# A change to a kernel

A Trainium2 kernel in Tile. Each change is traced through the code before it is run; then its result is given, and at the end why.

## The inputs

From the reference program:

~~~python
D_MODEL = 2048
BATCH = 1
SEQ = 256
DEPTH = 1
D_CONV = D_MODEL // 2
CONV_GROUPS = 16
CONV_WIDTH = 3
D_ATTN = D_MODEL - D_CONV
N_HEADS = 8
HEAD_DIM = D_ATTN // N_HEADS
D_MIX = D_CONV + D_ATTN
D_IN = 4 * D_CONV + 4 * D_ATTN
MOBA_BLOCK = 256
MOBA_TOPK = 3
Q_CHUNK = 64
EPS = 1e-6
kernel_name = "hymba_conv_moba_hybrid"
_drawn_inputs = setup_inputs
def setup_inputs(seed: int = 0) -> dict:
    key = jax.random.key(seed)
    ks = jax.random.split(key, 9)
    x = jax.random.normal(ks[0], (BATCH, SEQ, D_MODEL), jnp.float32)
    norm_gain = 1.0 + 0.1 * jax.random.normal(ks[1], (DEPTH, D_MODEL), jnp.float32)
    w_in = jax.random.normal(ks[2], (DEPTH, D_MODEL, D_IN), jnp.float32) * D_MODEL ** -0.5
    conv_w = jax.random.normal(ks[3], (DEPTH, CONV_WIDTH, D_CONV), jnp.float32) * CONV_WIDTH ** -0.5
    q_norm_gain = 1.0 + 0.1 * jax.random.normal(ks[4], (DEPTH, HEAD_DIM), jnp.float32)
    k_norm_gain = 1.0 + 0.1 * jax.random.normal(ks[5], (DEPTH, HEAD_DIM), jnp.float32)
    conv_out_gain = 1.0 + 0.1 * jax.random.normal(ks[6], (DEPTH, D_CONV), jnp.float32)
    attn_out_gain = 1.0 + 0.1 * jax.random.normal(ks[7], (DEPTH, D_ATTN), jnp.float32)
    w_out = jax.random.normal(ks[8], (DEPTH, D_MIX, D_MODEL), jnp.float32) * D_MIX ** -0.5
    return {"x": x, "norm_gain": norm_gain, "w_in": w_in, "conv_w": conv_w,
            "q_norm_gain": q_norm_gain, "k_norm_gain": k_norm_gain,
            "conv_out_gain": conv_out_gain, "attn_out_gain": attn_out_gain, "w_out": w_out}
def setup_inputs(seed=0):
    import zlib
    import numpy as np
    out = dict(_drawn_inputs(seed))
    spreads = {}
    factors = {}
    for name, (base, spread) in spreads.items():
        noise = np.random.default_rng([zlib.crc32(name.encode()), seed]).standard_normal(out[name].shape)
        drawn = base * np.exp(spread * noise) if base else spread * noise
        out[name] = __import__('jax').numpy.asarray(drawn.astype(out[name].dtype))
    for name, factor in factors.items():
        out[name] = (out[name] * factor).astype(out[name].dtype)
    return out
~~~

## The kernel

This version passes the check below.

~~~python
from contextlib import ExitStack
import numpy as np
import concourse.bass as bass
import concourse.tile as tile
from concourse import mybir
from concourse._compat import with_exitstack
from concourse.masks import make_identity
F32 = mybir.dt.float32
FR = mybir.dt.float32r
BF16 = mybir.dt.bfloat16
AF = mybir.ActivationFunctionType
OP = mybir.AluOpType
AX = mybir.AxisListType
P = 128
SEQ = 256
NT = SEQ // P
DM = 2048
KT = DM // P
DG = 1024
CW = 512
HD = 128
NH = DG // HD
HPC = CW // HD
PK = 2
EPS = 1e-6
MASKED = -3.0e38
ORDER = (("q", 0, 8), ("k", 0, 10), ("v", 0, 12), ("q", 1, 9), ("k", 1, 11), ("v", 1, 13),
         ("za", 0, 14), ("za", 1, 15),
         ("h", 0, 0), ("c", 0, 4), ("b", 0, 2), ("z", 0, 6),
         ("h", 1, 1), ("c", 1, 5), ("b", 1, 3), ("z", 1, 7))
G_IN, G_Q, G_K, G_C, G_A = 0, 16, 17, 18, 26
NPAR = 34
LEAD = 3
NWARM = 8
@with_exitstack
def hybrid_layer(ctx: ExitStack, tc: tile.TileContext, xT, x, w_in, w_out, par, conv_w, out):
    nc = tc.nc
    cst = ctx.enter_context(tc.tile_pool(name="cst", bufs=1))
    wp = ctx.enter_context(tc.tile_pool(name="wp", bufs=LEAD + 2))
    tp = ctx.enter_context(tc.tile_pool(name="tp", bufs=1))
    ps = ctx.enter_context(tc.tile_pool(name="ps", bufs=4, space=bass.MemoryType.PSUM))
    ctx.enter_context(tc.manual_schedule())
    def t2k(shape=(P, CW)):
        return tp.tile(list(shape), F32, name="t2k", bufs=14)
    def aux():
        return ps.tile([P, CW], F32, name="aux")
    prm = cst.tile([P, NPAR], F32, name="prm")
    warm = cst.tile([P, CW], BF16, name="warm")
    nc.vector.memset(warm, 0.0)
    a = aux()
    for i in range(NWARM):
        nc.tensor.matmul(a, warm[:, :P], warm, start=i == 0, stop=i == NWARM - 1)
    spark = cst.tile([P, 1], F32, name="spark")
    nc.scalar.activation(spark, warm[:, :1], AF.Copy)
    neg_half = cst.tile([P, NT * HPC], F32, name="neg_half")
    nc.gpsimd.memset(neg_half, -0.5)
    ident = cst.tile([P, P], F32, name="ident")
    make_identity(nc, ident)
    msk = cst.tile([P, 3, P], F32, name="msk")
    nc.gpsimd.memset(msk, 0.0)
    for b in (0, 2):
        nc.gpsimd.affine_select(out=msk[:, b], in_=msk[:, b], compare_op=OP.is_ge, fill=MASKED, base=0,
                                pattern=[[-1, P]], channel_multiplier=1)
    todo = {}
    def at(slot, f, *args):
        todo.setdefault(slot, []).append((f, args))
    def rsqrt_mean(dst, ssq, n, count):
        ms = tp.tile([P, NT * HPC], F32, name="ms", bufs=4)
        nc.vector.tensor_scalar(ms[:, :n], ssq, 1.0 / count, EPS, op0=OP.mult, op1=OP.add)
        nc.gpsimd.tensor_tensor(dst, ms[:, :n], neg_half[:, :n], op=OP.pow)
    def sum_squares(dst, src):
        junk = tp.tile([P, CW], BF16, name="junk", bufs=2)
        nc.scalar.activation(junk, src, AF.Square, accum_out=dst)
    xh = cst.tile([P, KT, SEQ], FR, name="xh")
    xl = cst.tile([P, KT, SEQ], FR, name="xl")
    x_raw = {}
    def load_xT(k, n):
        if k % PK == 0:
            x_raw[k // PK] = t2k((P, PK, SEQ))
        nc.sync.dma_start(x_raw[k // PK][:, k % PK:k % PK + n], xT[:, k:k + n])
        if k == 0:
            nc.sync.dma_start(prm, par)
    def split_x(k):
        src, g = x_raw[k // PK][:, k % PK], prm[:, G_IN + k:G_IN + k + 1]
        nc.scalar.activation(xh[:, k], src, AF.Copy, scale=g)
        nc.vector.scalar_tensor_tensor(xl[:, k], src, g, xh[:, k].bitcast(F32), op0=OP.mult, op1=OP.subtract)
    rx = cst.tile([P, NT], F32, name="rx")
    ssq_x = cst.tile([P, NT, DM // CW], F32, name="ssq_x")
    def load_x(n, t):
        r = t2k()
        nc.sync.dma_start(r, x[t * P:(t + 1) * P, n * CW:(n + 1) * CW])
        return r
    def x_squares(n, t, r):
        sum_squares(ssq_x[:, t, n:n + 1], r)
    def group_rms(r, ssq, n):
        tot = tp.tile([P, NT], F32, name="tot", bufs=2)
        nc.vector.tensor_reduce(tot, ssq, axis=AX.X, op=OP.add)
        rsqrt_mean(r, tot, NT, n)
    qkT, v_sb, o_sb, sq, ssq_h, r_h, qn = {}, {}, {}, {}, {}, {}, {}
    den = cst.tile([P, NT, NH], F32, name="den")
    rden = cst.tile([P, NT, NH], F32, name="rden")
    scale = HD ** -0.5
    def head_squares(key, t, acc):
        sq[key, t] = tp.tile([P, HPC, HD], F32, name="sq", bufs=2)
        nc.scalar.activation(sq[key, t], acc, AF.Square)
    def head_rms(key):
        ssq_h[key] = tp.tile([P, NT, HPC], F32, name="ssq", bufs=2)
        for t in range(NT):
            nc.vector.tensor_reduce(ssq_h[key][:, t], sq.pop((key, t)), axis=AX.X, op=OP.add)
            nc.vector.tensor_scalar(ssq_h[key][:, t], ssq_h[key][:, t], rx[:, t:t + 1], rx[:, t:t + 1],
                                    op0=OP.mult, op1=OP.mult)
        r_h[key] = tp.tile([P, NT, HPC], F32, name="r", bufs=2)
        rsqrt_mean(r_h[key].rearrange("p t h -> p (t h)"), ssq_h[key].rearrange("p t h -> p (t h)"), NT * HPC, HD)
    def head_norm(key, t, acc):
        f = tp.tile([P, HPC], F32, name="f", bufs=2)
        nc.vector.tensor_scalar(f, r_h[key][:, t], rx[:, t:t + 1], None, op0=OP.mult)
        qn[key, t] = t2k((P, HPC, HD))
        nc.vector.tensor_mul(qn[key, t], acc.rearrange("p (h d) -> p h d", h=HPC),
                             f[:, :, None].to_broadcast([P, HPC, HD]))
    def head_transposes(key, t, col):
        a = aux()
        for i in range(HPC):
            nc.tensor.transpose(a[:, i * P:(i + 1) * P], qn[key, t][:, i], ident)
        if t == 0:
            qkT[key] = tp.tile([P, HPC, SEQ], F32, name="qkT", bufs=4)
        return a
    def head_transposed(key, t, col, a):
        nc.scalar.activation(qkT[key][:, :, t * P:(t + 1) * P], a.rearrange("d (h t) -> d h t", h=HPC), AF.Copy,
                             scale=prm[:, col:col + 1])
    def then(slot, f, g, *args):
        r = f(*args)
        at(slot, g, *args, r)
    sc, mx, pr, pT = {}, {}, {}, {}
    def scores(h):
        c, i = divmod(h, HPC)
        q, k = qkT["q", c], qkT["k", c]
        a = sc[h] = aux()
        nc.tensor.matmul(a[:, :P], q[:, i, :P], k[:, i, :P], start=True, stop=True)
        nc.tensor.matmul(a[:, P:3 * P], q[:, i, P:], k[:, i, :], start=True, stop=True)
    parts = ((0, slice(0, P)), (1, slice(P, 3 * P)))
    def mask(h):
        s = pr[h] = tp.tile([P, 3 * P], F32, name="s", bufs=3)
        mx[h] = tp.tile([P, NT], F32, name="mx", bufs=2)
        m = msk.rearrange("p b k -> p (b k)")
        for t, sl in parts:
            nc.vector.tensor_tensor_reduce(out=s[:, sl], in0=sc[h][:, sl], in1=m[:, sl], scale=-scale, scalar=3.0e38,
                                           op0=OP.add, op1=OP.min, accum_out=mx[h][:, t:t + 1])
    def exponent(h):
        p = tp.tile([P, 3 * P], F32, name="p", bufs=3)
        for t, sl in parts:
            nc.scalar.activation(p[:, sl], pr[h][:, sl], AF.Exp, scale=-1.0, bias=mx[h][:, t:t + 1],
                                 accum_out=den[:, t, h:h + 1])
        pr[h] = p
    def p_transposes(h):
        nc.vector.reciprocal(rden[:, :, h], den[:, :, h])
        a = pT[h] = aux()
        for b in range(3):
            nc.tensor.transpose(a[:, b * P:(b + 1) * P], pr[h][:, b * P:(b + 1) * P], ident)
    def p_transposed(h):
        a, pT[h] = pT[h], tp.tile([P, 3 * P], F32, name="pT", bufs=2)
        nc.scalar.activation(pT[h], a[:, :3 * P], AF.Copy)
    def attend(h):
        c, i = divmod(h, HPC)
        a = sc[h] = aux()
        v0, v1 = (v_sb[c, t][:, i * HD:(i + 1) * HD] for t in range(NT))
        nc.tensor.matmul(a[:, :HD], pT[h][:, :P], v0, start=True, stop=True)
        nc.tensor.matmul(a[:, HD:2 * HD], pT[h][:, P:2 * P], v0, start=True, stop=False)
        nc.tensor.matmul(a[:, HD:2 * HD], pT[h][:, 2 * P:], v1, start=False, stop=True)
    def attended(h):
        c, i = divmod(h, HPC)
        if i == 0:
            for t in range(NT):
                o_sb[c, t] = t2k((P, HPC, HD))
        for t in range(NT):
            nc.scalar.activation(o_sb[c, t][:, i], sc[h][:, t * HD:(t + 1) * HD], AF.Copy, scale=rden[:, t, h:h + 1])
    yh = cst.tile([P, KT, SEQ], FR, name="yh")
    yl = cst.tile([P, KT, SEQ], FR, name="yl")
    ssq_a = cst.tile([P, NT, 2], F32, name="ssq_a")
    ssq_c = cst.tile([P, NT, 2], F32, name="ssq_c")
    r_a = cst.tile([P, NT], F32, name="r_a")
    r_c = cst.tile([P, NT], F32, name="r_c")
    ys = {}
    def y_gate(key, r, t, o, z):
        y = ys[key, t] = t2k()
        nc.vector.scalar_tensor_tensor(y, o, r[:, t:t + 1], z, op0=OP.mult, op1=OP.mult)
    def y_transposes(key, b, kt, col):
        a = aux()
        for j in range(2):
            for t in range(NT):
                nc.tensor.transpose(a[:, (j * NT + t) * P:(j * NT + t + 1) * P],
                                    ys[key, t][:, (b + j) * P:(b + j + 1) * P], ident)
        return a
    def y_transposed(key, b, kt, col, a):
        for j in range(2):
            src, g = a[:, j * SEQ:(j + 1) * SEQ], prm[:, col + j:col + j + 1]
            nc.scalar.activation(yh[:, kt + j], src, AF.Copy, scale=g)
            nc.vector.scalar_tensor_tensor(yl[:, kt + j], src, g, yh[:, kt + j].bitcast(F32),
                                           op0=OP.mult, op1=OP.subtract)
    def y_out(slot, key, kt, col):
        for b in (0, 2):
            at(slot + b // 2, then, slot + b // 2 + 1, y_transposes, y_transposed, key, b, kt + b, col + b)
    def flat(o):
        return o.rearrange("p h d -> p (h d)")
    h_sb, u_sb, cv, yc, z_sb, cw, sh = {}, {}, {}, {}, {}, {}, {}
    def conv_weights(c):
        cw[c] = tp.tile([P, 3, CW], F32, name="cw", bufs=1)
        nc.gpsimd.dma_start(cw[c], conv_w[:, c * CW:(c + 1) * CW].partition_broadcast(P))
    def shift(c):
        for s in (1, 2):
            for t in range(NT):
                sh[c, s, t] = t2k()
            nc.vector.memset(sh[c, s, 0][:s], 0.0)
            nc.gpsimd.dma_start(sh[c, s, 1][:s], u_sb[c, 0][P - s:])
            for t in range(NT):
                nc.gpsimd.dma_start(sh[c, s, t][s:112 + s], u_sb[c, t][:112])
                nc.gpsimd.dma_start(sh[c, s, t][112 + s:], u_sb[c, t][112:P - s])
    def conv_now(c, t):
        cv[c, t] = t2k()
        nc.vector.tensor_mul(cv[c, t], u_sb[c, t], cw[c][:, 2])
    def conv_tap(c, t, s):
        nc.vector.tensor_mul(sh[c, s, t], sh[c, s, t], cw[c][:, 2 - s])
        nc.vector.tensor_add(cv[c, t], cv[c, t], sh[c, s, t])
    def scaled(dst, key, c, t, acc, func, tag="t2k"):
        d = dst[key] = t2k() if tag == "t2k" else tp.tile([P, CW], F32, name=tag, bufs=4)
        nc.scalar.activation(d, acc, func, scale=rx[:, t:t + 1])
    def gated(dst, c, t, acc, other):
        d = dst[c, t] = t2k()
        nc.vector.scalar_tensor_tensor(d, acc, rx[:, t:t + 1], other[c, t], op0=OP.mult, op1=OP.mult)
    def finish(name, c, accs, e):
        T = range(NT)
        if name in ("q", "k"):
            key, col = (name, c), G_Q if name == "q" else G_K
            for t in T:
                at(e + 1, head_squares, key, t, accs[t])
                at(e + 4 + t, head_norm, key, t, accs[t])
                at(e + 6 + t, then, e + 7 + t, head_transposes, head_transposed, key, t, col)
            at(e + 2, head_rms, key)
        elif name == "v":
            for t in T:
                at(e + 1, scaled, v_sb, (c, t), c, t, accs[t], AF.Copy, "v")
            for i in range(HPC):
                h, b = c * HPC + i, e + 2 + 2 * i
                for d, f in enumerate((scores, mask, exponent, p_transposes, p_transposed, attend, attended)):
                    at(b + d, f, h)
        elif name == "h":
            for t in T:
                at(e + 1, scaled, h_sb, (c, t), c, t, accs[t], AF.Copy)
        elif name == "za":
            for t in T:
                at(e + 1, scaled, z_sb, ("a", c, t), c, t, accs[t], AF.Silu)
        elif name == "z":
            for t in T:
                at(e + 1, scaled, z_sb, ("c", c, t), c, t, accs[t], AF.Silu)
                at(e + 2, lambda c=c, t=t: y_gate(("c", c), r_c, t, yc[c, t], z_sb["c", c, t])) if c else None
        elif name == "c":
            for t in T:
                at(e + 1, gated, u_sb, c, t, accs[t], h_sb)
                at(e + 2, conv_now, c, t)
                for s in (1, 2):
                    at(e + 3 + 2 * t + s, conv_tap, c, t, s)
            at(e + 2, shift, c)
        elif name == "b":
            for t in T:
                at(e + 1, gated, yc, c, t, accs[t], cv)
                at(e + 2, lambda c=c, t=t: sum_squares(ssq_c[:, t, c:c + 1], yc[c, t]))
    ends = {(name, c): (n + 1) * (KT // PK) - 1 for n, (name, c, _) in enumerate(ORDER)}
    half = KT // 2
    attn_ks, conv_ks = list(range(half, KT, PK)), list(range(0, half, PK))
    pieces = [(w_in[col], "x", n, k) for n, (_, _, col) in enumerate(ORDER) for k in range(0, KT, PK)]
    for n, ks in ((0, attn_ks), (1, attn_ks), (0, conv_ks), (1, conv_ks), (2, attn_ks + conv_ks),
                  (3, attn_ks + conv_ks)):
        pieces += [(w_out[n], "y", n, k) for k in ks]
    NX = len(ORDER) * (KT // PK)
    raws, ws = {}, {}
    def load(j):
        if j < len(pieces):
            src, _, _, k = pieces[j]
            raw = raws[j] = wp.tile([P, PK, CW], F32, name="raw")
            if j < SINGLE:
                for i in range(PK):
                    nc.sync.dma_start(raw[:, i:i + 1], src[:, k + i:k + i + 1])
                    load_xT(k + i, 1)
                return
            if j < KT // PK:
                load_xT(k, PK)
            nc.sync.dma_start(raw, src[:, k:k + PK])
    def split(j):
        if j < len(pieces):
            raw = raws.pop(j)
            wh = wp.tile([P, PK, CW], FR, name="wh")
            wl = wp.tile([P, PK, CW], FR, name="wl")
            ws[j] = (wh, wl)
            for i in range(PK):
                if j < SINGLE:
                    nc.scalar.activation(wh[:, i], raw[:, i], AF.Copy)
                    nc.vector.tensor_tensor(wl[:, i], raw[:, i], wh[:, i].bitcast(F32), op=OP.subtract)
                if j < KT // PK:
                    split_x(j * PK + i)
            if j >= SINGLE:
                nc.scalar.activation(wh, raw, AF.Copy)
                nc.vector.tensor_tensor(wl, raw, wh.bitcast(F32), op=OP.subtract)
    def products(accs, ah, al, k, w, i, first, last, toks=range(NT)):
        wh, wl = w
        for t in toks:
            sh, sl = (a[:, k, t * P:(t + 1) * P] for a in (ah, al))
            nc.tensor.matmul(accs[t], sh, wh[:, i], start=first, stop=False)
            nc.tensor.matmul(accs[t], sh, wl[:, i], start=False, stop=False)
            nc.tensor.matmul(accs[t], sl, wh[:, i], start=False, stop=last)
    res = {}
    def load_res(n):
        for t in range(NT):
            res[n, t] = load_x(n, t)
    def store(n, t, acc, eng):
        r = res[n, t]
        nc.vector.tensor_add(r, acc, r)
        eng.dma_start(out[t * P:(t + 1) * P, n * CW:(n + 1) * CW], r)
    LOADS = LEAD + 3
    SINGLE = 4
    for n in range(DM // CW):
        for t in range(NT):
            at(n + 1, then, n + 4, load_x, x_squares, n, t)
    at(8, group_rms, rx, ssq_x, DM)
    e = ends["za", 1]
    for c in range(2):
        for t in range(NT):
            at(max(ends["v", 1] + 18, e + 1), lambda c=c, t=t: sum_squares(ssq_a[:, t, c:c + 1], flat(o_sb[c, t])))
            at(e + 6 + c, lambda c=c, t=t: y_gate(("a", c), r_a, t, flat(o_sb[c, t]), z_sb["a", c, t]))
        y_out(e + 8 + 2 * c, ("a", c), half + c * HPC, G_A + c * HPC)
    at(e + 4, group_rms, r_a, ssq_a, DG)
    e = ends["b", 1]
    at(e + 3, group_rms, r_c, ssq_c, DG)
    for t in range(NT):
        at(e + 5, lambda t=t: y_gate(("c", 0), r_c, t, yc[0, t], z_sb["c", 0, t]))
    y_out(e + 6, ("c", 0), 0, G_C)
    y_out(ends["z", 1] + 3, ("c", 1), HPC, G_C + HPC)
    for j in range(LOADS):
        load(j)
    for j in range(LEAD):
        split(j)
    accs = {}
    for j, (_, what, n, k) in enumerate(pieces):
        load(j + LOADS)
        split(j + LEAD)
        key = what, n
        if key not in accs:
            accs[key] = [ps.tile([P, CW], F32, name="acc") for _ in range(NT)]
            if what == "y":
                at(j + 1, load_res, n)
        ah, al = (xh, xl) if what == "x" else (yh, yl)
        first, last = (0, KT - 1) if what == "x" else (half, half - 1)
        w, end = ws.pop(j), k + PK - 1 == last
        if j == len(pieces) - 1:
            for t in range(NT):
                for i in range(PK):
                    products(accs[key], ah, al, k + i, w, i, False, k + i == last, [t])
                store(n, t, accs[key][t], nc.sync)
        else:
            for i in range(PK):
                products(accs[key], ah, al, k + i, w, i, k + i == first, k + i == last)
            if end and what == "x":
                finish(*ORDER[n][:2], accs[key], j)
            elif end:
                for t in range(NT):
                    at(j + 1, store, n, t, accs[key][t], nc.gpsimd)
        if what == "x" and k == 0 and ORDER[n][0] == "h":
            at(j, conv_weights, ORDER[n][1])
        for f, args in todo.pop(j, ()):
            f(*args)
    assert not todo, sorted(todo)
def kernel(**inputs):
    import concourse.bacc as bacc
    from concourse.bass_utils import run_bass_kernel_spmd
    a = {n: np.asarray(v) for n, v in inputs.items()}
    x = np.ascontiguousarray(a["x"][0])
    def columns(w):
        return np.ascontiguousarray(w.reshape(KT, P, -1, CW).transpose(2, 1, 0, 3))
    def by_partition(v):
        return v.reshape(-1, P).T
    par = np.ascontiguousarray(np.concatenate(
        [by_partition(a[n][0]) for n in ("norm_gain", "q_norm_gain", "k_norm_gain", "conv_out_gain", "attn_out_gain")],
        axis=1))
    arrays = {
        "xT": np.ascontiguousarray(x.reshape(SEQ, KT, P).transpose(2, 1, 0)),
        "x": x,
        "w_in": columns(a["w_in"][0]),
        "w_out": columns(a["w_out"][0]),
        "par": par,
        "conv_w": np.ascontiguousarray(a["conv_w"][0]),
    }
    nc = bacc.Bacc("TRN2", target_bir_lowering=False, num_devices=1)
    args = [nc.dram_tensor(f"in_{n}_dram", v.shape, mybir.dt.from_np(v.dtype), kind="ExternalInput").ap()
            for n, v in arrays.items()]
    o = nc.dram_tensor("out_dram", (SEQ, DM), F32, kind="ExternalOutput").ap()
    with tile.TileContext(nc) as tc:
        hybrid_layer(tc, *args, o)
    r = run_bass_kernel_spmd(nc, [{f"in_{n}_dram": v for n, v in arrays.items()}], core_ids=[0])
    return r.results[0]["out_dram"].reshape(1, SEQ, DM)
~~~

## The check

Each version is built for the chip and then run in the instruction-level simulator with its race detector on. The run must end, and the outputs must be finite and agree with the reference within bounds. A version can fail by a data race, a semaphore race, a deadlock, NaN or inf, wrong values, a read of memory that it has not written, or a refusal by the build. The simulator fills memory that was never written with NaN and refuses most reads of bytes that still belong to an earlier tile. Tile gives a tile its slot at its first write; tiles of one tag take their slots in the order in which the code first writes them, while other ready work may be reordered; a deadlock over slots is found when the kernel is built.

## Change 1, to the kernel above

~~~diff
--- before.py
+++ after.py
@@ -21,29 +21,32 @@
 HD = 128
 NH = DG // HD
 HPC = CW // HD
-PK = 2
+GW = 2 * P
+NG = DG // GW
+GPT = GW // P
 EPS = 1e-6
 MASKED = -3.0e38
-ORDER = (("q", 0, 8), ("k", 0, 10), ("v", 0, 12), ("q", 1, 9), ("k", 1, 11), ("v", 1, 13),
-         ("za", 0, 14), ("za", 1, 15),
-         ("h", 0, 0), ("c", 0, 4), ("b", 0, 2), ("z", 0, 6),
-         ("h", 1, 1), ("c", 1, 5), ("b", 1, 3), ("z", 1, 7))
-G_IN, G_Q, G_K, G_C, G_A = 0, 16, 17, 18, 26
-NPAR = 34
+A_ORDER = [(name, c) for c in range(DG // CW) for name in "qkv"]
+B_ORDER = [("a", g) for g in range(NG)] + [(name, g) for g in range(NG) for name in "hcbz"]
+FIRST = {name: n * DG for n, name in enumerate("hbczqkva")}
+G_IN, G_Q, G_K, G_C, G_A, C_W = 0, 16, 17, 18, 26, 34
+NPAR = C_W + 3 * DG // P
 LEAD = 3
+LOADS = LEAD + 3
+SINGLE = 4
 NWARM = 8
 @with_exitstack
-def hybrid_layer(ctx: ExitStack, tc: tile.TileContext, xT, x, w_in, w_out, par, conv_w, out):
+def hybrid_layer(ctx: ExitStack, tc: tile.TileContext, xT, x, w_a, w_b, w_out, par, out):
     nc = tc.nc
     cst = ctx.enter_context(tc.tile_pool(name="cst", bufs=1))
     wp = ctx.enter_context(tc.tile_pool(name="wp", bufs=LEAD + 2))
     tp = ctx.enter_context(tc.tile_pool(name="tp", bufs=1))
-    ps = ctx.enter_context(tc.tile_pool(name="ps", bufs=4, space=bass.MemoryType.PSUM))
+    ps = ctx.enter_context(tc.tile_pool(name="ps", bufs=1, space=bass.MemoryType.PSUM))
     ctx.enter_context(tc.manual_schedule())
     def t2k(shape=(P, CW)):
-        return tp.tile(list(shape), F32, name="t2k", bufs=14)
+        return tp.tile(list(shape), F32, name="t2k", bufs=12)
     def aux():
-        return ps.tile([P, CW], F32, name="aux")
+        return ps.tile([P, CW], F32, name="aux", bufs=4)
     prm = cst.tile([P, NPAR], F32, name="prm")
     warm = cst.tile([P, CW], BF16, name="warm")
     nc.vector.memset(warm, 0.0)
@@ -54,6 +57,8 @@
     nc.scalar.activation(spark, warm[:, :1], AF.Copy)
     neg_half = cst.tile([P, NT * HPC], F32, name="neg_half")
     nc.gpsimd.memset(neg_half, -0.5)
+    ones = cst.tile([P, P], F32, name="ones")
+    nc.gpsimd.memset(ones, 1.0)
     ident = cst.tile([P, P], F32, name="ident")
     make_identity(nc, ident)
     msk = cst.tile([P, 3, P], F32, name="msk")
@@ -64,53 +69,72 @@
     todo = {}
     def at(slot, f, *args):
         todo.setdefault(slot, []).append((f, args))
-    def rsqrt_mean(dst, ssq, n, count):
-        ms = tp.tile([P, NT * HPC], F32, name="ms", bufs=4)
-        nc.vector.tensor_scalar(ms[:, :n], ssq, 1.0 / count, EPS, op0=OP.mult, op1=OP.add)
-        nc.gpsimd.tensor_tensor(dst, ms[:, :n], neg_half[:, :n], op=OP.pow)
-    def sum_squares(dst, src):
-        junk = tp.tile([P, CW], BF16, name="junk", bufs=2)
-        nc.scalar.activation(junk, src, AF.Square, accum_out=dst)
-    xh = cst.tile([P, KT, SEQ], FR, name="xh")
-    xl = cst.tile([P, KT, SEQ], FR, name="xl")
+    def then(slot, f, g, *args):
+        r = f(*args)
+        at(slot, g, *args, r)
+    def rsqrt(dst, ms):
+        nc.gpsimd.tensor_tensor(dst, ms, neg_half[:, :ms.shape[-1]], op=OP.pow)
+    sums = {}
+    def add_squares(key, src):
+        sq = tp.tile([P, CW], F32, name="sq", bufs=2)
+        nc.scalar.activation(sq, src, AF.Square)
+        if key not in sums:
+            s = sums[key] = cst.tile([P, SEQ], F32, name="sums_" + key)
+            nc.vector.tensor_add(s, sq[:, :SEQ], sq[:, SEQ:])
+        else:
+            for i in range(2):
+                nc.vector.tensor_add(sums[key], sums[key], sq[:, i * SEQ:(i + 1) * SEQ])
+    def token_sums(key):
+        a = aux()
+        for t in range(NT):
+            nc.tensor.matmul(a[:, t:t + 1], sums[key][:, t * P:(t + 1) * P], ones[:, :1], start=True, stop=True)
+        return a
+    xs = cst.tile([P, KT, 2, SEQ], FR, name="xs")
     x_raw = {}
     def load_xT(k, n):
-        if k % PK == 0:
-            x_raw[k // PK] = t2k((P, PK, SEQ))
-        nc.sync.dma_start(x_raw[k // PK][:, k % PK:k % PK + n], xT[:, k:k + n])
+        if k % 2 == 0:
+            x_raw[k // 2] = t2k((P, 2, SEQ))
+        nc.sync.dma_start(x_raw[k // 2][:, k % 2:k % 2 + n], xT[:, k:k + n])
         if k == 0:
             nc.sync.dma_start(prm, par)
     def split_x(k):
-        src, g = x_raw[k // PK][:, k % PK], prm[:, G_IN + k:G_IN + k + 1]
-        nc.scalar.activation(xh[:, k], src, AF.Copy, scale=g)
-        nc.vector.scalar_tensor_tensor(xl[:, k], src, g, xh[:, k].bitcast(F32), op0=OP.mult, op1=OP.subtract)
+        src, g = x_raw[k // 2][:, k % 2], prm[:, G_IN + k:G_IN + k + 1]
+        nc.scalar.activation(xs[:, k, 0], src, AF.Copy, scale=g)
+        nc.vector.scalar_tensor_tensor(xs[:, k, 1], src, g, xs[:, k, 0].bitcast(F32), op0=OP.mult, op1=OP.subtract)
     rx = cst.tile([P, NT], F32, name="rx")
-    ssq_x = cst.tile([P, NT, DM // CW], F32, name="ssq_x")
-    def load_x(n, t):
-        r = t2k()
-        nc.sync.dma_start(r, x[t * P:(t + 1) * P, n * CW:(n + 1) * CW])
-        return r
-    def x_squares(n, t, r):
-        sum_squares(ssq_x[:, t, n:n + 1], r)
-    def group_rms(r, ssq, n):
-        tot = tp.tile([P, NT], F32, name="tot", bufs=2)
-        nc.vector.tensor_reduce(tot, ssq, axis=AX.X, op=OP.add)
-        rsqrt_mean(r, tot, NT, n)
-    qkT, v_sb, o_sb, sq, ssq_h, r_h, qn = {}, {}, {}, {}, {}, {}, {}
-    den = cst.tile([P, NT, NH], F32, name="den")
-    rden = cst.tile([P, NT, NH], F32, name="rden")
+    rxb = cst.tile([P, SEQ], F32, name="rxb")
+    rx2b = cst.tile([P, SEQ], F32, name="rx2b")
+    def x_rms(a):
+        ms = tp.tile([P, NT], F32, name="ms_x", bufs=1)
+        nc.vector.tensor_scalar(ms, a[:, :NT], 1.0 / DM, EPS, op0=OP.mult, op1=OP.add)
+        rsqrt(rx, ms)
+    def x_diagonal():
+        d = t2k((P, SEQ))
+        for t in range(NT):
+            nc.vector.tensor_scalar(d[:, t * P:(t + 1) * P], ident, rx[:, t:t + 1], None, op0=OP.mult)
+        return d
+    def x_rows(d):
+        a = aux()
+        nc.tensor.matmul(a[:, :SEQ], ones, d, start=True, stop=True)
+        return a
+    def x_rowed(a):
+        nc.scalar.activation(rxb, a[:, :SEQ], AF.Copy)
+        nc.scalar.activation(rx2b, a[:, :SEQ], AF.Square)
+    qkT, v_sb, sq, ssq_h, r_h, qn = {}, {}, {}, {}, {}, {}
+    oT = cst.tile([P, NH, SEQ], F32, name="oT")
     scale = HD ** -0.5
     def head_squares(key, t, acc):
         sq[key, t] = tp.tile([P, HPC, HD], F32, name="sq", bufs=2)
         nc.scalar.activation(sq[key, t], acc, AF.Square)
     def head_rms(key):
-        ssq_h[key] = tp.tile([P, NT, HPC], F32, name="ssq", bufs=2)
+        ssq = tp.tile([P, NT, HPC], F32, name="ssq", bufs=2)
         for t in range(NT):
-            nc.vector.tensor_reduce(ssq_h[key][:, t], sq.pop((key, t)), axis=AX.X, op=OP.add)
-            nc.vector.tensor_scalar(ssq_h[key][:, t], ssq_h[key][:, t], rx[:, t:t + 1], rx[:, t:t + 1],
-                                    op0=OP.mult, op1=OP.mult)
+            nc.vector.tensor_reduce(ssq[:, t], sq.pop((key, t)), axis=AX.X, op=OP.add)
+            nc.vector.tensor_scalar(ssq[:, t], ssq[:, t], rx[:, t:t + 1], rx[:, t:t + 1], op0=OP.mult, op1=OP.mult)
         r_h[key] = tp.tile([P, NT, HPC], F32, name="r", bufs=2)
-        rsqrt_mean(r_h[key].rearrange("p t h -> p (t h)"), ssq_h[key].rearrange("p t h -> p (t h)"), NT * HPC, HD)
+        ms = tp.tile([P, NT * HPC], F32, name="ms", bufs=2)
+        nc.vector.tensor_scalar(ms, ssq.rearrange("p t h -> p (t h)"), 1.0 / HD, EPS, op0=OP.mult, op1=OP.add)
+        rsqrt(r_h[key].rearrange("p t h -> p (t h)"), ms)
     def head_norm(key, t, acc):
         f = tp.tile([P, HPC], F32, name="f", bufs=2)
         nc.vector.tensor_scalar(f, r_h[key][:, t], rx[:, t:t + 1], None, op0=OP.mult)
@@ -127,10 +151,7 @@
     def head_transposed(key, t, col, a):
         nc.scalar.activation(qkT[key][:, :, t * P:(t + 1) * P], a.rearrange("d (h t) -> d h t", h=HPC), AF.Copy,
                              scale=prm[:, col:col + 1])
-    def then(slot, f, g, *args):
-        r = f(*args)
-        at(slot, g, *args, r)
-    sc, mx, pr, pT = {}, {}, {}, {}
+    sc, mx, pr, pT, den = {}, {}, {}, {}, {}
     def scores(h):
         c, i = divmod(h, HPC)
         q, k = qkT["q", c], qkT["k", c]
@@ -147,12 +168,17 @@
                                            op0=OP.add, op1=OP.min, accum_out=mx[h][:, t:t + 1])
     def exponent(h):
         p = tp.tile([P, 3 * P], F32, name="p", bufs=3)
+        den[h] = tp.tile([P, NT], F32, name="den", bufs=2)
         for t, sl in parts:
             nc.scalar.activation(p[:, sl], pr[h][:, sl], AF.Exp, scale=-1.0, bias=mx[h][:, t:t + 1],
-                                 accum_out=den[:, t, h:h + 1])
+                                 accum_out=den[h][:, t:t + 1])
         pr[h] = p
+    def normalize(h):
+        rden = tp.tile([P, NT], F32, name="rden", bufs=2)
+        nc.vector.reciprocal(rden, den[h])
+        for t, sl in parts:
+            nc.vector.tensor_scalar(pr[h][:, sl], pr[h][:, sl], rden[:, t:t + 1], None, op0=OP.mult)
     def p_transposes(h):
-        nc.vector.reciprocal(rden[:, :, h], den[:, :, h])
         a = pT[h] = aux()
         for b in range(3):
             nc.tensor.transpose(a[:, b * P:(b + 1) * P], pr[h][:, b * P:(b + 1) * P], ident)
@@ -163,207 +189,227 @@
         c, i = divmod(h, HPC)
         a = sc[h] = aux()
         v0, v1 = (v_sb[c, t][:, i * HD:(i + 1) * HD] for t in range(NT))
-        nc.tensor.matmul(a[:, :HD], pT[h][:, :P], v0, start=True, stop=True)
-        nc.tensor.matmul(a[:, HD:2 * HD], pT[h][:, P:2 * P], v0, start=True, stop=False)
-        nc.tensor.matmul(a[:, HD:2 * HD], pT[h][:, 2 * P:], v1, start=False, stop=True)
+        nc.tensor.matmul(a[:, :SEQ], v0, pT[h][:, :SEQ], start=True, stop=False)
+        nc.tensor.matmul(a[:, P:SEQ], v1, pT[h][:, SEQ:], start=False, stop=True)
     def attended(h):
-        c, i = divmod(h, HPC)
-        if i == 0:
-            for t in range(NT):
-                o_sb[c, t] = t2k((P, HPC, HD))
-        for t in range(NT):
-            nc.scalar.activation(o_sb[c, t][:, i], sc[h][:, t * HD:(t + 1) * HD], AF.Copy, scale=rden[:, t, h:h + 1])
+        nc.scalar.activation(oT[:, h], sc[h][:, :SEQ], AF.Copy)
     yh = cst.tile([P, KT, SEQ], FR, name="yh")
     yl = cst.tile([P, KT, SEQ], FR, name="yl")
-    ssq_a = cst.tile([P, NT, 2], F32, name="ssq_a")
-    ssq_c = cst.tile([P, NT, 2], F32, name="ssq_c")
+    def split_y(y, kt, col):
+        for i in range(GPT):
+            src, g = y[:, i], prm[:, col + i:col + i + 1]
+            nc.scalar.activation(yh[:, kt + i], src, AF.Copy, scale=g)
+            nc.vector.scalar_tensor_tensor(yl[:, kt + i], src, g, yh[:, kt + i].bitcast(F32),
+                                           op0=OP.mult, op1=OP.subtract)
     r_a = cst.tile([P, NT], F32, name="r_a")
     r_c = cst.tile([P, NT], F32, name="r_c")
-    ys = {}
-    def y_gate(key, r, t, o, z):
-        y = ys[key, t] = t2k()
-        nc.vector.scalar_tensor_tensor(y, o, r[:, t:t + 1], z, op0=OP.mult, op1=OP.mult)
-    def y_transposes(key, b, kt, col):
-        a = aux()
-        for j in range(2):
-            for t in range(NT):
-                nc.tensor.transpose(a[:, (j * NT + t) * P:(j * NT + t + 1) * P],
-                                    ys[key, t][:, (b + j) * P:(b + j + 1) * P], ident)
-        return a
-    def y_transposed(key, b, kt, col, a):
-        for j in range(2):
-            src, g = a[:, j * SEQ:(j + 1) * SEQ], prm[:, col + j:col + j + 1]
-            nc.scalar.activation(yh[:, kt + j], src, AF.Copy, scale=g)
-            nc.vector.scalar_tensor_tensor(yl[:, kt + j], src, g, yh[:, kt + j].bitcast(F32),
-                                           op0=OP.mult, op1=OP.subtract)
-    def y_out(slot, key, kt, col):
-        for b in (0, 2):
-            at(slot + b // 2, then, slot + b // 2 + 1, y_transposes, y_transposed, key, b, kt + b, col + b)
-    def flat(o):
-        return o.rearrange("p h d -> p (h d)")
-    h_sb, u_sb, cv, yc, z_sb, cw, sh = {}, {}, {}, {}, {}, {}, {}
-    def conv_weights(c):
-        cw[c] = tp.tile([P, 3, CW], F32, name="cw", bufs=1)
-        nc.gpsimd.dma_start(cw[c], conv_w[:, c * CW:(c + 1) * CW].partition_broadcast(P))
-    def shift(c):
-        for s in (1, 2):
-            for t in range(NT):
-                sh[c, s, t] = t2k()
-            nc.vector.memset(sh[c, s, 0][:s], 0.0)
-            nc.gpsimd.dma_start(sh[c, s, 1][:s], u_sb[c, 0][P - s:])
-            for t in range(NT):
-                nc.gpsimd.dma_start(sh[c, s, t][s:112 + s], u_sb[c, t][:112])
-                nc.gpsimd.dma_start(sh[c, s, t][112 + s:], u_sb[c, t][112:P - s])
-    def conv_now(c, t):
-        cv[c, t] = t2k()
-        nc.vector.tensor_mul(cv[c, t], u_sb[c, t], cw[c][:, 2])
-    def conv_tap(c, t, s):
-        nc.vector.tensor_mul(sh[c, s, t], sh[c, s, t], cw[c][:, 2 - s])
-        nc.vector.tensor_add(cv[c, t], cv[c, t], sh[c, s, t])
-    def scaled(dst, key, c, t, acc, func, tag="t2k"):
-        d = dst[key] = t2k() if tag == "t2k" else tp.tile([P, CW], F32, name=tag, bufs=4)
-        nc.scalar.activation(d, acc, func, scale=rx[:, t:t + 1])
-    def gated(dst, c, t, acc, other):
-        d = dst[c, t] = t2k()
-        nc.vector.scalar_tensor_tensor(d, acc, rx[:, t:t + 1], other[c, t], op0=OP.mult, op1=OP.mult)
-    def finish(name, c, accs, e):
-        T = range(NT)
-        if name in ("q", "k"):
-            key, col = (name, c), G_Q if name == "q" else G_K
-            for t in T:
-                at(e + 1, head_squares, key, t, accs[t])
-                at(e + 4 + t, head_norm, key, t, accs[t])
-                at(e + 6 + t, then, e + 7 + t, head_transposes, head_transposed, key, t, col)
-            at(e + 2, head_rms, key)
-        elif name == "v":
-            for t in T:
-                at(e + 1, scaled, v_sb, (c, t), c, t, accs[t], AF.Copy, "v")
-            for i in range(HPC):
-                h, b = c * HPC + i, e + 2 + 2 * i
-                for d, f in enumerate((scores, mask, exponent, p_transposes, p_transposed, attend, attended)):
-                    at(b + d, f, h)
+    def a_rms(a):
+        ms = tp.tile([P, NT], F32, name="ms_a", bufs=1)
+        nc.vector.tensor_scalar(ms, a[:, :NT], 1.0 / DG, EPS, op0=OP.mult, op1=OP.add)
+        rsqrt(r_a, ms)
+    def c_rms(a):
+        ms = tp.tile([P, NT], F32, name="ms_c", bufs=1)
+        nc.vector.tensor_mul(ms, a[:, :NT], rx)
+        nc.vector.tensor_mul(ms, ms, rx)
+        nc.vector.tensor_scalar(ms, ms, 1.0 / DG, EPS, op0=OP.mult, op1=OP.add)
+        rsqrt(r_c, ms)
+    def c_rms2():
+        nc.vector.tensor_mul(r_c, r_c, rx)
+    h_sb, u_sb, cv, yc, z_sb = {}, {}, {}, {}, {}
+    def by_channel(rows):
+        return rows[:, None, :].to_broadcast([P, GPT, SEQ])
+    def added(acc):
+        d = t2k((P, GPT, SEQ))
+        nc.scalar.activation(d, acc[:, :, SEQ:], AF.Copy)
+        nc.vector.tensor_add(d, acc[:, :, :SEQ], d)
+        return d
+    def h_done(g, acc):
+        h_sb[g] = added(acc)
+    def h_scaled(g):
+        nc.vector.tensor_mul(h_sb[g], h_sb[g], by_channel(rx2b))
+    def c_done(g, acc):
+        u_sb[g] = added(acc)
+        nc.vector.tensor_mul(u_sb[g], u_sb[g], h_sb[g])
+    def conv(g):
+        cv[g] = t2k((P, GPT, SEQ))
+        for i in range(GPT):
+            w = [prm[:, C_W + tap * (DG // P) + g * GPT + i:][:, :1] for tap in range(3)]
+            nc.scalar.activation(cv[g][:, i], u_sb[g][:, i], AF.Copy, scale=w[2])
+            for s in (1, 2):
+                d = cv[g][:, i, s:]
+                nc.vector.scalar_tensor_tensor(d, u_sb[g][:, i, :SEQ - s], w[2 - s], d, op0=OP.mult, op1=OP.add)
+    def b_done(g, acc):
+        yc[g] = added(acc)
+        nc.vector.tensor_mul(yc[g], yc[g], cv[g])
+    def z_done(g, acc):
+        z_sb[g] = added(acc)
+        nc.vector.tensor_mul(z_sb[g], z_sb[g], by_channel(rxb))
+    def z_silu(g):
+        nc.scalar.activation(z_sb[g], z_sb[g], AF.Silu)
+    def z_gate(g, o, kt, col):
+        y = z_sb[g]
+        nc.vector.tensor_mul(y, y, o)
+        split_y(y, kt + g * GPT, col + g * GPT)
+    def v_done(c, t, acc):
+        v_sb[c, t] = tp.tile([P, CW], F32, name="v", bufs=4)
+        nc.scalar.activation(v_sb[c, t], acc, AF.Copy, scale=rx[:, t:t + 1])
+    def finish_a(name, c, acc, e):
+        key, col = (name, c), G_Q if name == "q" else G_K
+        late = X_RMS if (name, c) == A_ORDER[0] else 0
+        for t in range(NT):
+            if name == "v":
+                at(e + 1, v_done, c, t, acc[:, t])
+            else:
+                at(e + 1, head_squares, key, t, acc[:, t])
+                at(max(e + 4, late + 2) + t, head_norm, key, t, acc[:, t])
+                at(max(e + 6, late + 4) + t, then, max(e + 7, late + 5) + t, head_transposes, head_transposed, key, t, col)
+        if name != "v":
+            at(max(e + 2, late + 1), head_rms, key)
+            return
+        for i in range(HPC):
+            h, b = c * HPC + i, e + 2 + 2 * i
+            for d, f in enumerate((scores, mask, exponent, normalize, p_transposes, p_transposed, attend, attended)):
+                at(b + d, f, h)
+    def finish_b(name, g, acc, e):
+        if name == "a":
+            at(e + 1, z_done, g, acc)
+            at(e + 2, z_silu, g)
+            at(A_DONE + 2 * g, lambda: z_gate(g, oT[:, g * GPT:(g + 1) * GPT], KT // 2, G_A))
         elif name == "h":
-            for t in T:
-                at(e + 1, scaled, h_sb, (c, t), c, t, accs[t], AF.Copy)
-        elif name == "za":
-            for t in T:
-                at(e + 1, scaled, z_sb, ("a", c, t), c, t, accs[t], AF.Silu)
-        elif name == "z":
-            for t in T:
-                at(e + 1, scaled, z_sb, ("c", c, t), c, t, accs[t], AF.Silu)
-                at(e + 2, lambda c=c, t=t: y_gate(("c", c), r_c, t, yc[c, t], z_sb["c", c, t])) if c else None
+            at(e + 1, h_done, g, acc)
+            at(e + 2, h_scaled, g)
         elif name == "c":
-            for t in T:
-                at(e + 1, gated, u_sb, c, t, accs[t], h_sb)
-                at(e + 2, conv_now, c, t)
-                for s in (1, 2):
-                    at(e + 3 + 2 * t + s, conv_tap, c, t, s)
-            at(e + 2, shift, c)
+            at(e + 1, c_done, g, acc)
+            at(e + 2, conv, g)
         elif name == "b":
-            for t in T:
-                at(e + 1, gated, yc, c, t, accs[t], cv)
-                at(e + 2, lambda c=c, t=t: sum_squares(ssq_c[:, t, c:c + 1], yc[c, t]))
-    ends = {(name, c): (n + 1) * (KT // PK) - 1 for n, (name, c, _) in enumerate(ORDER)}
-    half = KT // 2
-    attn_ks, conv_ks = list(range(half, KT, PK)), list(range(0, half, PK))
-    pieces = [(w_in[col], "x", n, k) for n, (_, _, col) in enumerate(ORDER) for k in range(0, KT, PK)]
-    for n, ks in ((0, attn_ks), (1, attn_ks), (0, conv_ks), (1, conv_ks), (2, attn_ks + conv_ks),
-                  (3, attn_ks + conv_ks)):
-        pieces += [(w_out[n], "y", n, k) for k in ks]
-    NX = len(ORDER) * (KT // PK)
+            at(e + 1, b_done, g, acc)
+            at(e + 2, lambda: add_squares("c", yc[g]))
+        else:
+            at(e + 1, z_done, g, acc)
+            at(e + 2, z_silu, g)
+            at(e + 3, lambda: z_gate(g, yc[g], 0, G_C))
+    units = [("A", n, w_a[n], KT) for n in range(len(A_ORDER))] + [("B", n, w_b[n], KT) for n in range(len(B_ORDER))]
+    units += [("Y", (n, k), w_out[n, :, k:k + KT // 2], KT // 2) for k in (KT // 2, 0) for n in range(DM // CW)]
+    pieces = []
+    for kind, n, w, kts in units:
+        pk, cols = (4, GW) if kind == "B" else (2, CW)
+        pieces += [(kind, n, w[:, k:k + pk], k, k + pk == kts, pk, cols) for k in range(0, kts, pk)]
     raws, ws = {}, {}
     def load(j):
-        if j < len(pieces):
-            src, _, _, k = pieces[j]
-            raw = raws[j] = wp.tile([P, PK, CW], F32, name="raw")
-            if j < SINGLE:
-                for i in range(PK):
-                    nc.sync.dma_start(raw[:, i:i + 1], src[:, k + i:k + i + 1])
-                    load_xT(k + i, 1)
-                return
-            if j < KT // PK:
-                load_xT(k, PK)
-            nc.sync.dma_start(raw, src[:, k:k + PK])
+        if j >= len(pieces):
+            return
+        _, _, src, _, _, pk, cols = pieces[j]
+        raw = raws[j] = wp.tile([P, pk, cols], F32, name="raw")
+        if j < SINGLE:
+            for i in range(2):
+                nc.sync.dma_start(raw[:, i:i + 1], src[:, i:i + 1])
+                load_xT(2 * j + i, 1)
+            return
+        if j < KT // 2:
+            load_xT(2 * j, 2)
+        nc.sync.dma_start(raw, src)
     def split(j):
-        if j < len(pieces):
-            raw = raws.pop(j)
-            wh = wp.tile([P, PK, CW], FR, name="wh")
-            wl = wp.tile([P, PK, CW], FR, name="wl")
-            ws[j] = (wh, wl)
-            for i in range(PK):
-                if j < SINGLE:
-                    nc.scalar.activation(wh[:, i], raw[:, i], AF.Copy)
-                    nc.vector.tensor_tensor(wl[:, i], raw[:, i], wh[:, i].bitcast(F32), op=OP.subtract)
-                if j < KT // PK:
-                    split_x(j * PK + i)
-            if j >= SINGLE:
-                nc.scalar.activation(wh, raw, AF.Copy)
-                nc.vector.tensor_tensor(wl, raw, wh.bitcast(F32), op=OP.subtract)
-    def products(accs, ah, al, k, w, i, first, last, toks=range(NT)):
-        wh, wl = w
-        for t in toks:
-            sh, sl = (a[:, k, t * P:(t + 1) * P] for a in (ah, al))
-            nc.tensor.matmul(accs[t], sh, wh[:, i], start=first, stop=False)
-            nc.tensor.matmul(accs[t], sh, wl[:, i], start=False, stop=False)
-            nc.tensor.matmul(accs[t], sl, wh[:, i], start=False, stop=last)
+        if j >= len(pieces):
+            return
+        raw = raws.pop(j)
+        wh = wp.tile(list(raw.shape), FR, name="wh")
+        wl = wp.tile(list(raw.shape), FR, name="wl")
+        ws[j] = (wh, wl)
+        if j < SINGLE:
+            for i in range(2):
+                nc.scalar.activation(wh[:, i], raw[:, i], AF.Copy)
+                nc.vector.tensor_tensor(wl[:, i], raw[:, i], wh[:, i].bitcast(F32), op=OP.subtract)
+                split_x(2 * j + i)
+            return
+        if j < KT // 2:
+            for i in range(2):
+                split_x(2 * j + i)
+        nc.scalar.activation(wh, raw, AF.Copy)
+        nc.vector.tensor_tensor(wl, raw, wh.bitcast(F32), op=OP.subtract)
+    def by_token(acc, sh, sl, w, i, first, last, cols=slice(0, CW)):
+        wh, wl = (a[:, i, cols] for a in w)
+        nc.tensor.matmul(acc, sh, wh, start=first, stop=False)
+        nc.tensor.matmul(acc, sh, wl, start=False, stop=False)
+        nc.tensor.matmul(acc, sl, wh, start=False, stop=last)
+    def by_chan(acc, k, w, i, first, last):
+        for b in range(GPT):
+            wh, wl = (a[:, i, b * P:(b + 1) * P] for a in w)
+            nc.tensor.matmul(acc[:, b], wh, xs[:, k].rearrange("p s t -> p (s t)"), start=first, stop=False)
+            nc.tensor.matmul(acc[:, b, :SEQ], wl, xs[:, k, 0], start=False, stop=last)
     res = {}
     def load_res(n):
         for t in range(NT):
-            res[n, t] = load_x(n, t)
-    def store(n, t, acc, eng):
-        r = res[n, t]
-        nc.vector.tensor_add(r, acc, r)
-        eng.dma_start(out[t * P:(t + 1) * P, n * CW:(n + 1) * CW], r)
-    LOADS = LEAD + 3
-    SINGLE = 4
-    for n in range(DM // CW):
-        for t in range(NT):
-            at(n + 1, then, n + 4, load_x, x_squares, n, t)
-    at(8, group_rms, rx, ssq_x, DM)
-    e = ends["za", 1]
-    for c in range(2):
-        for t in range(NT):
-            at(max(ends["v", 1] + 18, e + 1), lambda c=c, t=t: sum_squares(ssq_a[:, t, c:c + 1], flat(o_sb[c, t])))
-            at(e + 6 + c, lambda c=c, t=t: y_gate(("a", c), r_a, t, flat(o_sb[c, t]), z_sb["a", c, t]))
-        y_out(e + 8 + 2 * c, ("a", c), half + c * HPC, G_A + c * HPC)
-    at(e + 4, group_rms, r_a, ssq_a, DG)
-    e = ends["b", 1]
-    at(e + 3, group_rms, r_c, ssq_c, DG)
-    for t in range(NT):
-        at(e + 5, lambda t=t: y_gate(("c", 0), r_c, t, yc[0, t], z_sb["c", 0, t]))
-    y_out(e + 6, ("c", 0), 0, G_C)
-    y_out(ends["z", 1] + 3, ("c", 1), HPC, G_C + HPC)
+            r = res[n, t] = t2k()
+            nc.sync.dma_start(r, x[t * P:(t + 1) * P, n * CW:(n + 1) * CW])
+    def gather(n, t, acc, r, cols=slice(0, CW)):
+        d = res[n, t][:, cols]
+        nc.vector.scalar_tensor_tensor(d, acc, r[:, t:t + 1], d, op0=OP.mult, op1=OP.add)
+    def store(n, t, eng, cols=slice(0, CW)):
+        eng.dma_start(out[t * P:(t + 1) * P, n * CW + cols.start:n * CW + cols.stop], res[n, t][:, cols])
+    ends = {}
+    for j, (kind, n, _, _, last, _, _) in enumerate(pieces):
+        if last:
+            ends[kind, n] = j
+    for j in range(KT // 2):
+        at(j + 1, lambda j=j: add_squares("x", x_raw[j]))
+    X_RMS = KT // 2 + 3
+    at(X_RMS - 1, then, X_RMS, lambda: token_sums("x"), x_rms)
+    e = ends["A", 1]
+    at(e, then, e + 8, x_diagonal, lambda d, s=e + 9: at(s, x_rowed, x_rows(d)))
+    A_DONE = max(ends["A", len(A_ORDER) - 1] + 18, ends["B", NG - 1] + 3)
+    for g in range(NG):
+        at(ends["A", len(A_ORDER) - 1] + 12 + 2 * g, lambda g=g: add_squares("a", oT[:, g * GPT:(g + 1) * GPT]))
+    at(A_DONE + 4, then, A_DONE + 5, lambda: token_sums("a"), a_rms)
+    e = ends["B", len(B_ORDER) - 2]
+    at(e + 4, then, e + 5, lambda: token_sums("c"), c_rms)
+    at(e + 7, c_rms2)
     for j in range(LOADS):
         load(j)
     for j in range(LEAD):
         split(j)
-    accs = {}
-    for j, (_, what, n, k) in enumerate(pieces):
+    acc = None
+    for j, (kind, n, _, k, last, pk, _) in enumerate(pieces):
         load(j + LOADS)
         split(j + LEAD)
-        key = what, n
-        if key not in accs:
-            accs[key] = [ps.tile([P, CW], F32, name="acc") for _ in range(NT)]
-            if what == "y":
-                at(j + 1, load_res, n)
-        ah, al = (xh, xl) if what == "x" else (yh, yl)
-        first, last = (0, KT - 1) if what == "x" else (half, half - 1)
-        w, end = ws.pop(j), k + PK - 1 == last
-        if j == len(pieces) - 1:
-            for t in range(NT):
-                for i in range(PK):
-                    products(accs[key], ah, al, k + i, w, i, False, k + i == last, [t])
-                store(n, t, accs[key][t], nc.sync)
+        if k == 0:
+            acc = ps.tile([P, 2, CW], F32, name="acc", bufs=2)
+        w = ws.pop(j)
+        if kind == "B":
+            for i in range(pk):
+                by_chan(acc, k + i, w, i, k + i == 0, last and i == pk - 1)
+            if last:
+                finish_b(*B_ORDER[n], acc, j)
+        elif kind == "A":
+            for i in range(pk):
+                for t in range(NT):
+                    tok = slice(t * P, (t + 1) * P)
+                    by_token(acc[:, t], xs[:, k + i, 0, tok], xs[:, k + i, 1, tok], w, i, k + i == 0,
+                             last and i == pk - 1)
+            if last:
+                finish_a(*A_ORDER[n], acc, j)
         else:
-            for i in range(PK):
-                products(accs[key], ah, al, k + i, w, i, k + i == first, k + i == last)
-            if end and what == "x":
-                finish(*ORDER[n][:2], accs[key], j)
-            elif end:
+            n, k0 = n
+            tail = k0 == 0 and n == DM // CW - 1
+            if tail and k == 0:
+                acc = {(t, c): aux() for t in range(NT) for c in range(1 + t)}
+            if k0 and k == 0:
+                at(j, load_res, n)
+            if not tail:
+                order = [(i, t, slice(0, CW), acc[:, t]) for i in range(pk) for t in range(NT)]
+            else:
+                order = [(i, t, slice(c * CW // (1 + t), (c + 1) * CW // (1 + t)), acc[t, c][:, :CW // (1 + t)])
+                         for t, c in acc for i in range(pk)]
+            for i, t, c, ac in order:
+                tok = slice(t * P, (t + 1) * P)
+                by_token(ac, yh[:, k0 + k + i, tok], yl[:, k0 + k + i, tok], w, i, k + i == 0, last and i == pk - 1, c)
+                if tail and last and i == pk - 1:
+                    gather(n, t, ac, r_c, c)
+                    store(n, t, nc.sync, c)
+            if last and not tail:
                 for t in range(NT):
-                    at(j + 1, store, n, t, accs[key][t], nc.gpsimd)
-        if what == "x" and k == 0 and ORDER[n][0] == "h":
-            at(j, conv_weights, ORDER[n][1])
+                    at(j + 1, gather, n, t, acc[:, t], r_a if k0 else r_c)
+                    if not k0:
+                        at(j + 1, store, n, t, nc.gpsimd)
         for f, args in todo.pop(j, ()):
             f(*args)
     assert not todo, sorted(todo)
@@ -372,20 +418,21 @@
     from concourse.bass_utils import run_bass_kernel_spmd
     a = {n: np.asarray(v) for n, v in inputs.items()}
     x = np.ascontiguousarray(a["x"][0])
-    def columns(w):
-        return np.ascontiguousarray(w.reshape(KT, P, -1, CW).transpose(2, 1, 0, 3))
+    def columns(w, firsts, width):
+        w = w.reshape(KT, P, -1)
+        return np.ascontiguousarray(np.stack([w[:, :, f:f + width].transpose(1, 0, 2) for f in firsts]))
     def by_partition(v):
         return v.reshape(-1, P).T
     par = np.ascontiguousarray(np.concatenate(
-        [by_partition(a[n][0]) for n in ("norm_gain", "q_norm_gain", "k_norm_gain", "conv_out_gain", "attn_out_gain")],
-        axis=1))
+        [by_partition(a[n][0]) for n in ("norm_gain", "q_norm_gain", "k_norm_gain", "conv_out_gain", "attn_out_gain")]
+        + [by_partition(a["conv_w"][0, tap]) for tap in range(3)], axis=1))
     arrays = {
         "xT": np.ascontiguousarray(x.reshape(SEQ, KT, P).transpose(2, 1, 0)),
         "x": x,
-        "w_in": columns(a["w_in"][0]),
-        "w_out": columns(a["w_out"][0]),
+        "w_a": columns(a["w_in"][0], [FIRST[name] + c * CW for name, c in A_ORDER], CW),
+        "w_b": columns(a["w_in"][0], [FIRST[name] + g * GW for name, g in B_ORDER], GW),
+        "w_out": columns(a["w_out"][0], range(0, DM, CW), CW),
         "par": par,
-        "conv_w": np.ascontiguousarray(a["conv_w"][0]),
     }
     nc = bacc.Bacc("TRN2", target_bir_lowering=False, num_devices=1)
     args = [nc.dram_tensor(f"in_{n}_dram", v.shape, mybir.dt.from_np(v.dtype), kind="ExternalInput").ap()
~~~

### Trace

1. The diff, in order.
- Constants: `GW` = 256, `NG` = 4, `GPT` = 2, `NPAR` = 34 + 24 = 58; unit lists `A_ORDER` (6) and `B_ORDER` (20).
- Pools: `t2k` 14 to 12 slots; PSUM `aux` 4 one-bank slots, `acc` 2 slots of `[P, 2, CW]`.
- Norms: `add_squares`, `token_sums` and `x_diagonal`/`x_rows` replace the row sums; tags `sq`, `sums_*`, `ms_*`.
- `xh`/`xl` merge into `xs`.
- Attention: `normalize` added, `attend` turned round, output in `oT`.
- Conv half channel-major; shift DMAs and `cw` removed; taps come from `prm`.
- Output: `r_a`, `r_c` applied in `gather`; attention units first; the last unit uses three `aux` tiles.
- Host: `w_a`, `w_b`, three conv rows in `par`.

2. PSUM space. `acc` takes 2 × 4096 = 8192 bytes and `aux` 4 × 2048 = 8192; the sum is the 16 KiB partition exactly. `acc[:, b]` and `acc[:, t]` are 512 fp32, one bank each. The last unit's unwritten `acc` tile needs no slot, since its name is rebound to `aux()` tiles before any write.

3. SBUF, in bytes per partition with small tiles rounded to 32.
- `cst`: prm 256, warm 1024, spark and neg_half 64, ones and ident 1024, msk 1536, xs 32768, rx 32, rxb and rx2b 2048, oT 8192, yh and yl 32768, r_a and r_c 64, sums 3072; 82848.
- `wp`: 3 × 5 × 4096 = 61440.
- `tp`: t2k 24576, sq 4096, qkT 16384, s and p 9216, pT 3072, v 8192; 65536, plus about 544 of small tiles.
- Total 210368, against about 208 KiB usable (the Trainium skill's SBUF page). It fits by about 2.6 KB.

4. Does an accumulation lose a part? In `by_chan` the first matmul of a bank, with `start=first`, covers all 512 columns, and the `wl` matmul adds to `[:SEQ]`. For k=0 the bits of all columns are set before the narrower add. The upper half never gets `stop=True`, but the Trainium skill's PSUM page says last_mm has no observable effect. `attend` likewise starts `a[:, :SEQ]`, then adds v1 to `a[:, P:SEQ]`. In `token_sums` the t=1 start clears bits, not the t=0 data, and nothing adds to t=0 later. This closes.

5. Values in B. Columns `:SEQ` hold wh·xh + wl·xh and `SEQ:` holds wh·xl; `added` sums them, with only one PSUM operand on VectorE. `h` is multiplied by `rx2b`, so `u` carries both rx factors before the taps mix tokens. `b` stays unscaled; `c_rms` multiplies the mean square by rx twice, and `c_rms2` puts the missing rx into `r_c`. `z` gets `rxb` before `Silu`. Since r depends on the token alone, applying it after the product in `gather` is exact algebra.

6. Conv taps: shift s uses `w[2 - s]` and reads `u[:, i, :SEQ - s]` into `cv[:, i, s:]`, matching the removed `cw[c][:, 2 - s]` with zeros shifted in. Column `C_W + tap*8 + g*2 + i` is the host's `by_partition(conv_w[0, tap])`, whose last index is 57, inside 58.

7. Attention. pT blocks are (q0,k0), (q1,k0), (q1,k1). v0 as stationary with `pT[:, :SEQ]` gives d × 256 queries; v1 with block 2 adds to queries 128 to 255. `normalize` divides p by query row before the transpose, so the dropped per-row scale is replaced. `oT[:, 2g:2g+2]` has channel g·256 + i·128 + p, the layout of `acc[:, i]` for unit ("a", g).

8. Slot times. A pieces are 0–47, B 48–127, Y 128–159.
- x squares run at 1–8, `token_sums("x")` at 10, `x_rms` at 11; `head_rms` of q0 is delayed to 12 and norms to 13, 14. The q0 `acc` slot is wanted again at piece 16, after both reads.
- `x_diagonal` 15, `x_rows` 23, `x_rowed` 24; the first reader of `rx2b` is `h_scaled` at 69 (h0 ends at 67).
- Heads 4–7 start at 49, 51, 53, 55; the last `attended` is at 62. `add_squares("a")` runs at 59, 61, 63, 65, each after its two heads; the first two use heads finished by 38.
- `A_DONE` = max(65, 63 + 3) = 66: gates at 66–72, sums at 70, `a_rms` at 71.
- The last `b` ends at 123: squares 125, sums 127, `c_rms` 128, `c_rms2` 130. The last z gate is at 130; conv `yh` is first read at 144.
Every reader follows its writer, so Tile sees the dependency. The latest deferred slot is 156, so `todo` empties.

9. Does a shared tag deadlock? For `sq`, slot 8 runs the last x square first, since it was registered before the loop; then two `head_squares` tiles are held until 12. The next `sq` tiles come at 16. For `t2k`, x_raw needs at most 8; the four "a" gates plus `h`, `u`, `cv`, `yc` and `z` stay under 12. At 128 `yc[3]` and `z_sb[3]` live to 130 while residuals grow 2, 4, 6, 8. For `aux`, heads two slots apart make three tiles in one slot (`scores`, `p_transposes`, `attend`), all read in the next slot; the q1 transpose at 37 meets only `attend` there. The tail's three fit four. This closes.

10. Operand legality. `activation(sq, src)` with `[P, 512]` against `[P, 2, 256]` mirrors the earlier square of a flat acc into `[P, HPC, HD]`; counts are equal. GpSimd `pow` sees only SBUF tiles. `xs[:, k]` flattens contiguously, and its FR bytes are written by `split_x` ahead of use. `raw` is 4096 bytes in both shapes. Each VectorE instruction has at most one PSUM tensor input, which the PSUM page of the Trainium skill requires. The in-place `scalar_tensor_tensor` on `d` uses one identical range.

11. Tail and host. At piece 156 `acc` becomes keys (0,0), (1,0), (1,1), of widths 512, 256, 256; weight columns, residual columns and store columns use the same slice. Pieces 157–159 keep the dictionary, as `k == 0` is false. Gathers for `r_a` precede those for `r_c` on the same residual. `FIRST` for "hbczqkva" gives the former column numbers: h 0, b 1024, c 2048, z 3072, q 4096. Lambdas in `finish_b` bind parameters, and loop lambdas bind defaults.

12. Weighing: no fault was found. The riskiest new access is the narrower accumulation in `by_chan`, closed by the 512-column `start=first` matmul ahead of it in the same bank. Residual risk lies in the 2.6 KB of SBUF slack and in the simulator's view of the missing `stop=True` on the upper half. The forecast is a pass.

Verdict before the run: it passes the check (chance of passing: 83 in 100).

### Result

The version passed the check.

## Why change 1 passed

A near version read memory that it had not written, or went out of bounds:

~~~text
RuntimeError: Attempt to read data for sbuf tensor rxb_102 (id: 15) accessed memory that's uninitialized
~~~

From that version to this one:

~~~diff
--- before.py
+++ after.py
@@ -356,5 +356,5 @@
     at(X_RMS - 1, then, X_RMS, lambda: token_sums("x"), x_rms)
     e = ends["A", 1]
-    at(e, then, e + 8, x_diagonal, lambda d: at(e + 9, x_rowed, x_rows(d)))
+    at(e, then, e + 8, x_diagonal, lambda d, s=e + 9: at(s, x_rowed, x_rows(d)))
     A_DONE = max(ends["A", len(A_ORDER) - 1] + 18, ends["B", NG - 1] + 3)
     for g in range(NG):
~~~

The easiest place to break is the row form of `rx`. `x_rowed` is the only writer of `rxb` and `rx2b`, and it is filed only when a deferred lambda runs.

Here `at(e, then, e + 8, x_diagonal, lambda d, s=e + 9: at(s, x_rowed, x_rows(d)))` stores `s` while `e` is `ends["A", 1]` = 15. So `x_diagonal` runs at 15, `x_rows` at 23 and `x_rowed` at 24. The first reader of `rxb` is `z_done` of ("a", 0), at 51 + 1 = 52; the first reader of `rx2b` is `h_scaled` at 69.

The near version wrote `at(e + 9, ...)` in the lambda body. That body runs at slot 23, after setup has rebound `e = ends["B", len(B_ORDER) - 2]` = 123. `x_rowed` is then filed at 132, and `z_done` at 52 reads `rxb` first. The message names `rxb` as uninitialized, which fits. The name being rebound comes from the code; the refusal of unwritten bytes comes from the message. The other deferred lambdas take defaults, use parameters of `finish_b`, or only call `token_sums` on a fixed key.

On a chip. No chip run of this version is shown, and a pass in the simulator leaves that open.

The trace in hindsight. The forecast was right. Step 8 decided it: its slots 15, 23 and 24 recount correctly, and with the readers it lists they put writers first. It gives the first reader of `rx2b` (69) but omits the earlier reader of `rxb` at 52, the one the near version hit. Step 11 clears the `finish_b` and loop lambdas, but not the one outside any loop that carries `s=e + 9`, so the trace used 24 without saying that `s` had stored it while `e` was 15. Step 12 named `by_chan` as the riskiest access instead. The pass settles, for this check, step 12's two doubts: the SBUF slack of about 2,500 bytes, and the upper half left without `stop=True`.

To carry over. When a change defers work through a lambda that schedules a further step, check whether each name in its body is rebound before the body runs, then compare the resulting slot with the first reader of every tile that step writes.
